# A change to a kernel

A Trainium2 kernel in raw Bass for eight cores. Each change is traced through the code before it is run; then its result is given, and at the end why.

## The inputs

From the reference program:

~~~python
D_MODEL = 1024
BATCH = 4
SEQ = 8192
DEPTH = 1
MEM_LEN = 256
MIX_WIDTH = D_MODEL
ATT_WIDTH = MIX_WIDTH // 2
CONV_WIDTH = MIX_WIDTH - ATT_WIDTH
ATT_HEADS = 4
ATT_HEAD_DIM = ATT_WIDTH // ATT_HEADS
QK_DIM = ATT_HEAD_DIM // 2
QK_TOTAL = ATT_HEADS * 2 * QK_DIM
CONV_GROUPS = 4
CONV_GROUP_DIM = CONV_WIDTH // CONV_GROUPS
CONV_KERNEL = 31
IN_COLS = 2 * QK_TOTAL + ATT_WIDTH + 2 * CONV_WIDTH
MEM_HEADS = 4
MEM_HEAD_DIM = D_MODEL // MEM_HEADS
D_FF = -(-8 * D_MODEL // (3 * 256)) * 256
Q_BLOCK = 128
LN_EPS = 1e-5
DEEPNORM_ALPHA = (2 * DEPTH) ** 0.25
DEEPNORM_BETA = (8 * DEPTH) ** -0.25
def setup_inputs(seed: int = 0) -> dict:
    key = jax.random.key(seed)
    ks = iter(jax.random.split(key, 40))
    def nrm(shape, scale):
        return jax.random.normal(next(ks), shape, jnp.float32) * scale
    def gain(shape):
        return 1.0 + nrm(shape, 0.02)
    L = DEPTH
    d = {}
    d["x"] = nrm((BATCH, SEQ, D_MODEL), 1.0)
    d["mem"] = nrm((BATCH, MEM_LEN, D_MODEL), 1.0)
    d["in_norm_g"] = gain((D_MODEL,))
    d["in_norm_b"] = nrm((D_MODEL,), 0.02)
    d["w_in"] = nrm((L, D_MODEL, IN_COLS), D_MODEL ** -0.5)
    d["lambda_q1"] = nrm((L, QK_DIM), 0.1)
    d["lambda_k1"] = nrm((L, QK_DIM), 0.1)
    d["lambda_q2"] = nrm((L, QK_DIM), 0.1)
    d["lambda_k2"] = nrm((L, QK_DIM), 0.1)
    d["subln_g"] = gain((L, ATT_HEAD_DIM))
    d["conv_w"] = nrm((L, CONV_KERNEL, CONV_WIDTH), CONV_KERNEL ** -0.5)
    d["conv_b"] = nrm((L, CONV_WIDTH), 0.02)
    d["conv_norm_g"] = gain((L, CONV_WIDTH))
    d["conv_norm_b"] = nrm((L, CONV_WIDTH), 0.02)
    d["w_pw"] = nrm((L, CONV_WIDTH, CONV_WIDTH), CONV_WIDTH ** -0.5)
    d["b_pw"] = nrm((L, CONV_WIDTH), 0.02)
    d["w_o"] = nrm((L, MIX_WIDTH, D_MODEL), DEEPNORM_BETA * MIX_WIDTH ** -0.5)
    d["ln1_g"] = gain((L, D_MODEL))
    d["ln1_b"] = nrm((L, D_MODEL), 0.02)
    d["w_q_mem"] = nrm((L, D_MODEL, D_MODEL), D_MODEL ** -0.5)
    d["w_kv_mem"] = nrm((L, D_MODEL, 2 * D_MODEL), D_MODEL ** -0.5)
    d["w_o_mem"] = nrm((L, D_MODEL, D_MODEL), DEEPNORM_BETA * D_MODEL ** -0.5)
    d["ln2_g"] = gain((L, D_MODEL))
    d["ln2_b"] = nrm((L, D_MODEL), 0.02)
    d["w_gate"] = nrm((L, D_MODEL, D_FF), D_MODEL ** -0.5)
    d["w_up"] = nrm((L, D_MODEL, D_FF), D_MODEL ** -0.5)
    d["w_down"] = nrm((L, D_FF, D_MODEL), DEEPNORM_BETA * D_FF ** -0.5)
    d["ln3_g"] = gain((L, D_MODEL))
    d["ln3_b"] = nrm((L, D_MODEL), 0.02)
    return d
~~~

## The kernel

This version passes the check below. Parts that the changes do not touch are left out, as marked.

~~~python
import math
from collections import namedtuple
from contextlib import ExitStack
import numpy as np
import ml_dtypes
import concourse.bass as bass
import concourse.mybir as mybir
from concourse.bass_utils import run_bass_kernel_spmd
F32 = mybir.dt.float32
BF16 = mybir.dt.bfloat16
AF = mybir.ActivationFunctionType
ALU = mybir.AluOpType
# ... lines 13 to 17 left out
NQT = 8
DFF = 2816
NFT = 22
MEM = 256
EPS = 1e-5
# ... lines 23 to 30 left out
C_CB, C_CNG, C_CNB, C_BPW, C_SUB, C_CW = 48, 52, 56, 60, 64, 65
NCOLP = 192
class Sig:
# ... lines 34 to 39 left out
    def mark(self, *key):
        self.n += self.step
        self.val[key] = self.n
        return self.sem, self.step
    def at(self, *key):
        return self.sem, self.val.get(key, 0) if self.filling else self.val[key]
    def now(self):
        return self.sem, self.n
# ... lines 48 to 54 left out
    def wait_ge(self, sem, val):
        if val > self.seen.get(id(sem), 0):
            self.seen[id(sem)] = val
            self.h.wait_ge(sem, val)
# ... lines 59 to 63 left out
    def mark(self):
        return self.off
    def reset(self, m):
        self.off = m
    def alloc(self, shape, dt):
        n = 1
        for s in shape[1:]:
            n *= s
        esz = 2 if dt == BF16 else 4
        size = (n * esz + 63) // 64 * 64
        assert self.off + size <= self.nbytes, ("SBUF arena overflow", self.off, size, self.nbytes)
        v = self.U[0:shape[0], self.off // 2:self.off // 2 + (n * esz) // 2]
        self.off += size
        if dt == F32:
            v = v.bitcast(F32)
        if len(shape) == 3:
            v = v.rearrange("p (a b) -> p a b", a=shape[1])
        elif len(shape) == 4:
            v = v.rearrange("p (a b c) -> p a b c", a=shape[1], b=shape[2])
        return v
UNITS = [(J, hh, G, m) for J in range(NQT) for hh in range(4) for G in range(J + 1) for m in range(8)]
NU = len(UNITS)
# ... lines 86 to 101 left out
def make_plan():
# ... lines 103 to 105 left out
    for J in range(NQT):
        u0, n = FIRST_OF[J, 0], 32 * (J + 1)
        parts = [(kd, a, b, p, np_) for kd, a, b, np_ in pieces_of(J + 1) for p in range(np_)] if J + 1 < NQT else []
        done = 0
# ... lines 110 to 142 left out
def iteration(it):
    m = it if it < NQT else None
    a = it - 1 if it else None
    if a is None:
        front = [("mtp", dt) for dt in range(8)] + [("kc", nt) for nt in range(8)] + [("vc", v) for v in range(4)]
        back = []
    else:
        front = [("fgu", a, ft) for ft in range(NFT)]
        back = [("fd", a, nh, s) for nh in range(2) for s in range(6)]
    out = []
    def fill(q, n):
        for _ in range(n):
            if q:
                out.append(q.pop(0))
    def mix(*s):
        if m is not None:
            out.append(s)
# ... lines 160 to 168 left out
    if a is None:
        fill(front, 8)
    for ct in range(1, 4):
        fill(front, 1)
        mix("glu", m, ct)
# ... lines 174 to 176 left out
    fill(front, 1)
    ffn("r3", a, 2, 3)
    if a:
# ... lines 180 to 191 stand in the diff
    fill(front, 1)
    mix("pw", m)
    fill(front, 1)
    mix("wo", m, 0, 0)
    mix("wo", m, 0, 1)
    fill(front, 2)
    mix("wo", m, 1, 0)
    mix("wo", m, 1, 1)
    for tb in range(4):
        mix("lns", m, 1, tb)
        fill(front, 1)
    for tb in range(4):
# ... lines 204 to 224 left out
    for tb in range(4):
# ... lines 226 to 228 left out
    for tb in range(4):
        mix("z", m, 2, tb)
    fill(back, len(back))
    for tb in range(4):
# ... lines 233 to 236 left out
MSLABS = []
FSLABS = []
# ... lines 239 to 248 left out
NM, NF = 17, 34
# ... lines 250 to 264 left out
def banks_of(s):
    k = s[0]
    if k in ("gluh", "glu"):
        b = 6 if k == "gluh" else 4 + 2 * (s[2] % 2)
        return [b, b + 1]
# ... lines 270 to 276 stand in the diff
        return [4 + s[2] % 4]
    if k == "pw" or k in ("wo", "om") and s[3] == 0:
        return [4, 5, 6, 7]
# ... lines 280 to 295 left out
BANK_PREV = {}
_held = {}
for _s in SCHED:
# ... lines 299 to 314 stand in the diff
    nc = bass.Bass("TRN2", target_bir_lowering=False)
    def din(name, shape, dt=F32):
        return nc.dram_tensor(name, list(shape), dt, kind="ExternalInput").ap()
    xkv = din("xkv", [SEQ, D])
    memd = din("mem", [MEM, D])
    w_in = din("w_in", [D, 2560])
    w_pw = din("w_pw", [512, 512])
    w_o = din("w_o", [D, D])
    w_q_mem = din("w_q_mem", [D, D])
    w_kv_mem = din("w_kv_mem", [D, 2 * D])
    w_o_mem = din("w_o_mem", [D, D])
    w_gate = din("w_gate", [D, DFF])
    w_up = din("w_up", [D, DFF])
    w_down = din("w_down", [DFF, D])
    colp_d = din("colp", [128, NCOLP])
    rowp_d = din("rowp", [8, D])
    lamv_d = din("lamv", [4, 64])
    ident_d = din("ident", [128, 128], BF16)
    dmask_d = din("dmask", [128, 128], BF16)
    kones_d = din("kones", [128, 128], BF16)
# ... lines 335 to 345 stand in the diff
        ARENA_BYTES = 212800
        U = st.enter_context(nc.sbuf_tensor("U", [128, ARENA_BYTES // 2], BF16))
        AR = Arena(U, ARENA_BYTES)
        PSt = [st.enter_context(nc.psum_tensor("PS%d" % i, [128, 1024], F32)) for i in range(4)]
        REG = [PSt[i // 2][:, (i % 2) * 512:(i % 2 + 1) * 512] for i in range(8)]
        def bank_bf(bk):
            return REG[bk].bitcast(BF16)
        colp = AR.alloc([128, NCOLP], F32)
        ident = AR.alloc([128, 128], BF16)
# ... lines 355 to 359 left out
        lamv = AR.alloc([128, 4, 64], F32)
        sc = AR.alloc([128, 16], F32)
        lamt = AR.alloc([128, 2, 64], F32)
        ones_bf = AR.alloc([128, 128], BF16)
# ... lines 364 to 400 left out
        gluT = AR.alloc([128, 4, 4, 160], BF16)
        nb = [AR.alloc([128, 4, 128], BF16) for _ in range(2)]
# ... lines 403 to 405 left out
        siluT = AR.alloc([128, 4, 512], BF16)
        cT = AR.alloc([128, 4, 512], BF16)
# ... lines 408 to 410 left out
        memT = AR.alloc([128, 8, MEM], BF16)
        AR.reset(cmark)
        PTc = [AR.alloc([128, 2, 512], BF16) for _ in range(2)]
# ... lines 414 to 421 stand in the diff
        nmr = AR.alloc([128, 4, 4], F32)
        stc = AR.alloc([128, 4, 6], F32)
        mvc = AR.alloc([128, 4, 4, 2], F32)
        vtc = AR.alloc([128, 4], F32)
# ... lines 426 to 428 left out
        xT = AR.alloc([128, 8, 640], BF16)
        R = [AR.alloc([128, 4, D], F32) for _ in range(2)]
        kcT = AR.alloc([128, 8, MEM], BF16)
# ... lines 432 to 437 stand in the diff
            if k == "gluh":
                return T.dve_glu.at(s[1], "h") if bk == 6 else T.act_glu.at(s[1], "h")
# ... lines 440 to 445 stand in the diff
            if k == "tp":
                return (T.act_tp if s[3] % 2 else T.dve_tp).at(*s[1:4])
            if k == "q":
# ... lines 449 to 493 left out
        def sp_phase_b(h, w):
# ... lines 495 to 505 left out
            def load_att(ck):
                h.dma_start(out=attT, in_=bass.AP(at_d.tensor, ck * 512, [
                    [NOWN, 128], [128 * NOWN, 4], [1, 512]])).then_inc(*T.atin.mark(ck))
            def load_rows(ck, li):
                for rb in range(2):
                    h.dma_start(out=gbt[li % 2][rb], in_=bass.AP(rowp_d.tensor, (2 * li + rb) * D,
                                                                 [[0, 128], [1, D]])).then_inc(
                        *(T.g1 if li % 2 else T.g0).mark(ck, li))
            w.wait_ge(*T.pe_pv.at(LASTU))
# ... lines 515 to 522 stand in the diff
                    if ring == "m" and i + NMS < len(MSLABS):
                        w.wait_ge(*slab_free(s))
                        load_m(i + NMS)
# ... lines 526 to 531 stand in the diff
                    for i in range(NFS):
                        load_f(i)
                    load_rows(0, 0)
                    load_rows(0, 1)
                elif k == "q" and s[2] == 7 and s[1] + 1 < NQT:
                    w.wait_ge(*T.pe_q.at(s[1], 7))
                    load_xT(s[1] + 1)
                elif k == "wo" and s[2:] == (1, 1) and s[1] + 1 < NQT:
                    w.wait_ge(*T.pe_res.at(s[1], 0, 1, 3))
# ... lines 541 to 552 left out
                                    in_=R[s[1] % 2]).then_inc(*T.out.mark(s[1]))
                elif s == ("mtp", 7):
                    w.wait_ge(*T.dve_mem.at("z", 1))
# ... lines 556 to 588 stand in the diff
                    w.wait_ge(*T.pool_ln.now())
                    h.tensor_scalar(out=vtl[:, 0:1], in0=mv[:, li, tb, 1:2], scalar1=EPS, scalar2=1.0, op0=ALU.add,
                                    op1=ALU.mult).then_inc(*T.pool_ln.mark("v", ck, li, tb))
                    w.wait_ge(*T.pool_ln.now())
                    h.tensor_tensor(out=mv[:, li, tb, 1:2], in0=vtl[:, 0:1], in1=mhalf[:, 0:1],
                                    op=ALU.pow).then_inc(*T.pool_ln.mark("rstd", ck, li, tb))
                    if li < 3 and tb % 2:
                        w.wait_ge(*T.pool_ln.now())
                        h.tensor_tensor(out=vtl[:, 1:2], in0=mv[:, li, tb, 0:1], in1=mv[:, li, tb, 1:2],
                                        op=ALU.mult).then_inc(*T.pool_ln.mark("mr", ck, li, tb))
                        w.wait_ge(*T.pool_ln.now())
                        h.tensor_scalar(out=nmr[:, li, tb:tb + 1], in0=vtl[:, 1:2], scalar1=-1.0, scalar2=0.0,
                                        op0=ALU.mult, op1=ALU.add).then_inc(*T.pool_ln.mark("nmr", ck, li, tb))
        def pe_phase_b(h, w, mm):
# ... lines 603 to 606 left out
            def gluh(m):
                w.wait_ge(*T.xtin.at(m))
                for pi, nm in ((0, "val"), (1, "gate")):
                    for ct in range(4):
                        w.wait_ge(*m_in(nm, m, ct // 2))
                        sl = cols256(mslab(nm, m, ct // 2))
                        for dt in range(8):
                            t = mm(REG[6 + pi][:, ct * 128:(ct + 1) * 128], sl[:, dt, (ct % 2) * 128:(ct % 2 + 1) * 128],
                                   xT[:, dt, 512:640], dt == 0, dt == 7)
                t.then_inc(*T.pe_glu.mark(m, "h"))
            def glu(m, ct):
                b = 4 + 2 * (ct % 2)
                for pi, nm in ((0, "val"), (1, "gate")):
                    w.wait_ge(*m_in(nm, m, ct // 2))
                    sl = cols256(mslab(nm, m, ct // 2))
                    for dt in range(8):
                        t = mm(REG[b + pi], sl[:, dt, (ct % 2) * 128:(ct % 2 + 1) * 128], xT[:, dt, 0:512], dt == 0,
# ... lines 624 to 644 stand in the diff
                w.wait_ge(*m_in("pw", m, 0))
                sl = rows512(mslab("pw", m, 0))
                for nt in range(4):
                    for ct in range(4):
                        w.wait_ge(*T.act_cn.at(m, ct))
                        t = mm(REG[4 + nt], sl[:, ct, nt * 128:(nt + 1) * 128], siluT[:, ct, :], ct == 0, ct == 3)
                    t.then_inc(*T.pe_pw.mark(m, nt))
            def out_proj(nm, m, li, nh, half):
                w.wait_ge(*m_in(nm, m, 2 * nh + half))
                sl = rows512(mslab(nm, m, 2 * nh + half))
                for tb in range(4):
# ... lines 656 to 666 left out
                    if half:
                        t.then_inc(*T.pe_res.mark(m, li, nh, tb))
                    elif tb == 3:
                        t.then_inc(*T.pe_half.mark(m, li, nh))
            def tp(ck, li, dt):
# ... lines 672 to 675 left out
                t.then_inc(*T.pe_tp.mark(ck, li, dt))
# ... lines 677 to 714 left out
            def fd(a, nh, s):
# ... lines 716 to 718 left out
                for tb in range(4):
# ... lines 720 to 723 left out
                    if s == 5:
                        t.then_inc(*T.pe_res.mark(a, 2, nh, tb))
                    elif tb == 3:
                        t.then_inc(*T.pe_fd.mark(a, nh, s))
            def mtp(dt):
# ... lines 729 to 732 left out
                t.then_inc(*T.pe_mem.mark("tp", dt))
            def kc(nt):
                w.wait_ge(*T.kvin.at("all"))
# ... lines 736 to 739 left out
                t.then_inc(*T.pe_mem.mark("kc", nt))
            def vcp(v):
# ... lines 742 to 745 left out
                t.then_inc(*T.pe_mem.mark("vc", v))
            w.wait_ge(*T.act_p.at(LASTU))
            w.wait_ge(*T.dve_oc.at(4 * NQT - 1, 2))
            w.wait_ge(*T.dve_ev.at("ft", NQT - 1, 3))
            for s in SCHED:
                k = s[0]
                take(s)
                if k == "gluh":
                    gluh(s[1])
                elif k == "glu":
# ... lines 756 to 761 stand in the diff
                    pw(s[1])
                elif k == "wo":
                    out_proj("wo", s[1], 0, s[2], s[3])
# ... lines 765 to 786 left out
        def act_phase_b(h, w):
            for s in SCHED:
                k = s[0]
# ... lines 790 to 796 stand in the diff
                    w.wait_ge(*T.pe_glu.at(m, ct))
                    if ct:
                        w.wait_ge(*(T.dve_glu.at(m, ct - 2) if ct > 1 else T.dve_glu.at(m, "h")))
                    elif m:
# ... lines 801 to 810 stand in the diff
                    m = s[1]
                    for nt in range(4):
                        w.wait_ge(*T.pe_pw.at(m, nt))
                        h.activation(out=cT[:, nt, :], in_=REG[4 + nt], func=AF.Identity,
                                     bias=colp[:, C_BPW + nt:C_BPW + nt + 1], scale=1.0).then_inc(
                            *T.act_pw.mark(m, nt))
                elif k == "z" and s[3] % 2:
                    ck, li, tb = s[1:4]
                    w.wait_ge(*T.pool_ln.at("nmr", ck, li, tb))
                    w.wait_ge(*zb_free(ck, li))
                    h.activation(out=zb[:, tb, :], in_=R[ck % 2][:, tb, :], func=AF.Identity,
                                 bias=nmr[:, li, tb:tb + 1], scale=mv[:, li, tb, 1:2]).then_inc(
                        *T.act_ln.mark("z", ck, li, tb))
                elif k == "tp" and s[3] % 2:
                    ck, li, dt = s[1:4]
                    w.wait_ge(*T.pe_tp.at(ck, li, dt))
                    g, b = (C_G1, C_B1) if li == 1 else (C_G2, C_B2)
                    h.activation(out=(xT[:, dt, 0:512] if li == 1 else xT2[:, dt, :]),
                                 in_=bank_bf(4 + dt % 4)[:, 0:512], func=AF.Identity,
                                 bias=colp[:, b + dt:b + dt + 1], scale=colp[:, g + dt:g + dt + 1]).then_inc(
                        *T.act_tp.mark(ck, li, dt))
                elif k == "q":
                    m, nt = s[1:3]
                    w.wait_ge(*T.pe_q.at(m, nt))
                    h.activation(out=qcT[:, nt, :], in_=REG[4 + nt % 4], func=AF.Identity,
                                 scale=1.0 / 16.0).then_inc(*T.act_q.mark(m, nt))
# ... lines 837 to 843 left out
                elif k == "den":
# ... lines 845 to 850 left out
                    h.activation(out=rinv, in_=REG[6], func=AF.Ln).then_inc(*T.act_ca.mark("ln", m, hh))
                    w.wait_ge(*T.act_ca.now())
                    h.activation(out=rinv, in_=rinv, func=AF.Exp, scale=-1.0).then_inc(*T.act_ca.mark("ri", m, hh))
                elif k == "fgu":
# ... lines 855 to 858 left out
                    h.activation(out=sg[ft % 2], in_=REG[2 * (ft % 2)], func=AF.Silu).then_inc(
                        *T.act_ffn.mark(a, ft))
                elif k == "kc":
                    nt = s[1]
                    w.wait_ge(*T.pe_mem.at("kc", nt))
                    h.activation(out=kcT[:, nt, :], in_=REG[2 + nt % 2][:, 0:MEM], func=AF.Copy).then_inc(
# ... lines 865 to 869 left out
        def dve_phase_b(h, w):
            def residual(ck, li, nh, bank0):
                for tb in range(4):
                    w.wait_ge(*T.pe_res.at(ck, li, nh, tb))
                    w.wait_ge(*T.dve_r3.at(ck, li, tb))
                    rv = R[ck % 2][:, tb, nh * 512:(nh + 1) * 512]
                    h.scalar_tensor_tensor(out=rv, in0=rv, scalar=ALPHA, in1=REG[bank0 + tb], op0=ALU.mult,
                                           op1=ALU.add).then_inc(*T.dve_res.mark(ck, li, nh, tb))
            def lns(ck, li, tb):
                w.wait_ge(*T.dve_res.now())
                w.wait_ge(*T.dve_ln.now())
                for half in range(2):
                    h.bn_stats(out=stt[:, tb, half, :], in_=R[ck % 2][:, tb, half * 512:(half + 1) * 512]).then_inc(
                        *T.dve_ln.mark("st", ck, li, tb, half))
                w.wait_ge(*T.dve_ln.now())
# ... lines 885 to 887 left out
            def r3(ck, li, tb):
# ... lines 889 to 893 left out
                else:
                    mu, rs = mv[:, li, tb, 0:1], mv[:, li, tb, 1:2]
                    w.wait_ge(*T.pool_ln.at("rstd", ck, li, tb))
                    if li < 3:
                        w.wait_ge(*(T.act_ln if tb % 2 else T.dve_ln).at("z", ck, li, tb))
                w.wait_ge(*(T.g1 if li % 2 else T.g0).at(ck, li))
                h.scalar_tensor_tensor(out=rv, in0=rv, scalar=mu, in1=gbt[li % 2][0], op0=ALU.subtract,
                                       op1=ALU.mult).then_inc(*T.dve_r3.mark("g", ck, li, tb))
                w.wait_ge(*T.dve_r3.now())
# ... lines 903 to 917 stand in the diff
                    w.wait_ge(*T.xmem.at("mem"))
                    w.wait_ge(*T.pe_pv.at(LASTU))
                    for j in range(2):
                        h.tensor_copy(out=zb[:, j, :], in_=R[1][:, j, :]).then_inc(*T.dve_mem.mark("z", j))
                elif k == "mtp":
                    w.wait_ge(*T.pe_mem.at("tp", s[1]))
                    h.tensor_copy(out=memT[:, s[1], :], in_=bank_bf(s[1] % 2)[:, 0:256]).then_inc(
                        *T.dve_mem.mark("memT", s[1]))
                elif k == "vc":
                    v = s[1]
                    w.wait_ge(*T.pe_mem.at("vc", v))
                    h.tensor_copy(out=vc[:, v % 2, (v // 2) * 512:(v // 2 + 1) * 512], in_=REG[2 + v % 2]).then_inc(
                        *T.dve_mem.mark("vc", v))
                elif k == "gluh":
                    m = s[1]
                    w.wait_ge(*T.act_glu.at(m, "h"))
                    if m:
                        w.wait_ge(*T.pe_res.at(m - 1, 1, 1, 3))
                    h.scalar_tensor_tensor(out=gluT.rearrange("p a b c -> p (a b) c")[:, :, 0:32],
                                           in0=tg[0].rearrange("p (a b) -> p a b", b=32), scalar=1.0,
                                           in1=REG[6].rearrange("p (a b) -> p a b", b=32),
                                           op0=ALU.add, op1=ALU.mult).then_inc(*T.dve_glu.mark(m, "h"))
                    if m == 0:
                        w.wait_ge(*T.dve_glu.now())
                        h.tensor_scalar(out=gluT[:, :, 0, 0:32], in0=gluT[:, :, 0, 0:32], scalar1=hmask[:, 0:1],
                                        scalar2=None, op0=ALU.mult).then_inc(*T.dve_glu.mark("done", m))
                    else:
                        T.dve_glu.val["done", m] = T.dve_glu.n
                elif k == "glu":
                    m, ct = s[1:3]
                    w.wait_ge(*T.act_glu.at(m, ct))
                    h.scalar_tensor_tensor(out=gluT[:, ct, :, 32:160],
# ... lines 950 to 961 stand in the diff
                        t = h.bn_aggr(out=mvc[:, ct, tb, :], in_=stc[:, tb, :])
                    t.then_inc(*T.dve_cn.mark("mv", m, ct))
                elif k == "cx":
                    m, ct = s[1:3]
                    g = 4 * m + ct - 2
                    if g >= 0:
# ... lines 968 to 974 stand in the diff
                elif k in ("wo", "om") and s[3]:
                    residual(s[1], 0 if k == "wo" else 1, s[2], 4)
                elif k == "fd" and s[3] == 5:
# ... lines 978 to 980 left out
                elif k == "z" and s[3] % 2 == 0:
                    ck, li, tb = s[1:4]
                    w.wait_ge(*T.pool_ln.at("rstd", ck, li, tb))
                    w.wait_ge(*zb_free(ck, li))
                    h.tensor_scalar(out=zb[:, tb, :], in0=R[ck % 2][:, tb, :], scalar1=mv[:, li, tb, 0:1],
                                    scalar2=mv[:, li, tb, 1:2], op0=ALU.subtract, op1=ALU.mult).then_inc(
                        *T.dve_ln.mark("z", ck, li, tb))
                elif k == "tp" and s[3] % 2 == 0:
                    ck, li, dt = s[1:4]
                    w.wait_ge(*T.pe_tp.at(ck, li, dt))
                    g, b = (C_G1, C_B1) if li == 1 else (C_G2, C_B2)
                    h.tensor_scalar(out=(xT[:, dt, 0:512] if li == 1 else xT2[:, dt, :]),
                                    in0=bank_bf(4 + dt % 4)[:, 0:512], scalar1=colp[:, g + dt:g + dt + 1],
                                    scalar2=colp[:, b + dt:b + dt + 1], op0=ALU.mult, op1=ALU.add).then_inc(
# ... lines 995 to 997 left out
                elif k in ("den", "pv1"):
# ... lines 999 to 1002 left out
                    h.tensor_tensor(out=caT[:, nt, :], in0=REG[6 if k == "pv1" else 7], in1=rinv,
                                    op=ALU.mult).then_inc(*T.dve_ca.mark(m, nt))
                elif k == "fgu":
# ... lines 1006 to 1008 left out
                    h.tensor_tensor(out=hT[:, ft, :], in0=sg[ft % 2], in1=REG[2 * (ft % 2) + 1],
                                    op=ALU.mult).then_inc(*T.dve_ffn.mark(a, ft))
# ... lines 1011 to 1014 left out
        LASTU = NU - 1
        def sp_program(h):
            w = Waits(h)
            h.dma_start(out=colp, in_=colp_d).then_inc(*T.const.mark("colp"))
            h.dma_start(out=ident, in_=ident_d).then_inc(*T.const.mark("ident"))
# ... lines 1020 to 1025 left out
            h.dma_start(out=lamv, in_=bass.AP(lamv_d.tensor, 0, [[0, 128], [64, 4], [1, 64]])).then_inc(
# ... lines 1027 to 1049 left out
            for u in range(-1, NU + 1):
                if u == LAST_OF[NQT - 1, 2] + 1:
                    w.wait_ge(*T.pe_piece.at("q", NQT - 1, 3))
                    w.wait_ge(*T.xsp.at(2 * NQT - 1))
# ... lines 1054 to 1059 left out
                    w.wait_ge(*T.pe_qk.at(LAST_OF[NQT - 1, 2]))
                    w.wait_ge(*T.wcast.at("all"))
# ... lines 1062 to 1073 left out
        def pool_program(h):
            w = Waits(h)
            h.memset(mhalf, -0.5).then_inc(*T.pool_init.mark("half"))
# ... lines 1077 to 1079 left out
            def rstd(s):
# ... lines 1081 to 1083 left out
                w.wait_ge(*T.pool_rs.now())
                h.tensor_scalar(out=vtmp[:, 0:1], in0=lnA[:, b, 1:2], scalar1=EPS, scalar2=1.0, op0=ALU.add,
                                op1=ALU.mult).then_inc(*T.pool_rs.mark("v", s))
                w.wait_ge(*T.pool_rs.now())
                h.tensor_tensor(out=lnA[:, b, 1:2], in0=vtmp[:, 0:1], in1=mhalf[:, 0:1], op=ALU.pow).then_inc(
                    *T.pool_rs.mark(s))
            def fin(J, hh):
                w.wait_ge(*T.dve_fin.at("ss", J, hh))
                w.wait_ge(*T.pool_fin.now())
                h.tensor_tensor(out=fg[:, 0, :], in0=frc[:, 0:8:2], in1=frc[:, 0:8:2], op=ALU.mult).then_inc(
                    *T.pool_fin.mark("a", J, hh))
                w.wait_ge(*T.pool_fin.now())
# ... lines 1096 to 1106 left out
            def cast(i):
                if i < NM:
                    nm, _, n = MSLABS[i]
                    dst = wsm_d[i]
                else:
                    nm, _, n = FSLABS[i - NM]
# ... lines 1113 to 1149 left out
        def pe_program(h):
            w = Waits(h)
            def mm(out, lhsT, rhs, start, stop):
                return h.matmul(out, lhsT=lhsT, rhs=rhs, start=start, stop=stop, skip_group_check=True)
# ... lines 1154 to 1233 left out
        def dve_phase_a(h, w):
# ... lines 1235 to 1298 left out
            def fill(u):
                for kd, a, b, p, n in PLAN[u]:
                    if p < n - 1:
                        continue
                    evac(kd, a, b)
                    if a + 1 < 2 * NQT and kd == "k":
                        s = 4 * (a + 1)
                        if b == 0:
                            ln_stats(s)
                        elif b == 1:
                            ln_stats(s + 1)
                            ln_apply(s)
                        elif b == 2:
                            ln_apply(s + 1)
                            ln_stats(s + 2)
                        else:
                            ln_stats(s + 3)
                            ln_apply(s + 2)
                    elif a + 1 < 2 * NQT and kd == "v" and b == 0:
                        ln_apply(4 * (a + 1) + 3)
# ... lines 1319 to 1341 left out
            def squares(J, hh):
                w.wait_ge(*T.dve_fin.now())
                h.tensor_tensor(out=Osq, in0=ft32, in1=ft32, op=ALU.mult).then_inc(*T.dve_fin.mark("sq", J, hh))
                w.wait_ge(*T.dve_fin.now())
                h.reduce_sum(out=fss, in_=Osq, axis=AX.X).then_inc(*T.dve_fin.mark("ss", J, hh))
            def scale(J, hh):
                w.wait_ge(*T.pool_fin.at(J, hh))
                if (J, hh) != (0, 0):
                    w.wait_ge(*T.pe_piece.at("ft", *((J, hh - 1) if hh else (J - 1, 3))))
# ... lines 1351 to 1353 left out
                t.then_inc(*T.dve_fin.mark("b", J, hh))
# ... lines 1355 to 1374 left out
        def act_phase_a(h, w):
            w.wait_ge(*T.dve_init.at("lsum"))
            h.activation(out=sc[:, 3:5], in_=sc[:, 1:3], func=AF.Exp).then_inc(*T.act_init.mark("lamexp"))
            w.wait_ge(*T.const.at("all"))
            for u in range(NU):
# ... lines 1380 to 1382 left out
                w.wait_ge(*T.pe_qk.at(u))
                if u >= 3:
                    w.wait_ge(*T.pe_pv.at(u - 3))
                h.activation(out=Pt[u % 3][:, :, q0:512],
                             in_=PSt[u % 2].rearrange("p (a b) -> p a b", a=2)[:, :, q0:512],
                             func=AF.Exp, bias=btab[:, bcol:bcol + 1], scale=1.0).then_inc(*T.act_p.mark(u))
# ... lines 1389 to 1403 left out
        def _(h):
            pe_program(h)
        @block.scalar
        def _(h):
            act_program(h)
        @block.vector
        def _(h):
            dve_program(h)
        @block.gpsimd
        def _(h):
            pool_program(h)
        @block.sync
        def _(h):
# ... lines 1417 to 1419 left out
def _consts(parity):
    bf = ml_dtypes.bfloat16
    ident = np.eye(128, dtype=np.float32).astype(bf)
# ... lines 1423 to 1441 left out
    return dict(ident=ident, dmask=dmask, kones=kones.astype(bf), qrows=qrows.reshape(128, -1).astype(bf),
                btab=bt.reshape(128, -1), hmask=hmask)
def kernel(x, mem, in_norm_g, in_norm_b, w_in, lambda_q1, lambda_k1, lambda_q2, lambda_k2,
# ... lines 1445 to 1451 left out
    colp = np.zeros((128, NCOLP), f32)
    colp[:, C_G0:C_G0 + 8] = colv(in_norm_g, 8)
    colp[:, C_B0:C_B0 + 8] = colv(in_norm_b, 8)
    colp[:, C_G1:C_G1 + 8] = colv(ln1_g[0], 8)
    colp[:, C_B1:C_B1 + 8] = colv(ln1_b[0], 8)
    colp[:, C_G2:C_G2 + 8] = colv(ln2_g[0], 8)
    colp[:, C_B2:C_B2 + 8] = colv(ln2_b[0], 8)
    colp[:, C_CB:C_CB + 4] = colv(conv_b[0], 4)
    colp[:, C_CNG:C_CNG + 4] = colv(conv_norm_g[0], 4)
    colp[:, C_CNB:C_CNB + 4] = colv(conv_norm_b[0], 4)
    colp[:, C_BPW:C_BPW + 4] = colv(b_pw[0], 4)
# ... lines 1463 to 1468 stand in the diff
    shared = dict(
        w_in=np.ascontiguousarray(np.asarray(w_in, f32)[0]), w_pw=np.ascontiguousarray(np.asarray(w_pw, f32)[0]),
        w_o=np.ascontiguousarray(np.asarray(w_o, f32)[0]), w_q_mem=np.ascontiguousarray(np.asarray(w_q_mem, f32)[0]),
        w_kv_mem=np.ascontiguousarray(np.asarray(w_kv_mem, f32)[0]),
# ... lines 1473 to 1479 stand in the diff
        xb = x[b].reshape(NBLK, 128, D)
        xp = np.zeros((NQT, 2, 4, 128, D), f32)
        for jb in range(32):
# ... lines 1483 to 1487 left out
        m.update(xkv=xp.reshape(SEQ, D),
# ... lines 1489 to 1501 left out
~~~

## The check

Each version is built for the chip and then run in the instruction-level simulator with its race detector on. The run must end, and the outputs must be finite and agree with the reference within bounds. A version can fail by a data race, a semaphore race, a deadlock, NaN or inf, wrong values, a read of memory that it has not written, or a refusal by the build. The simulator fills memory that was never written with NaN and refuses most reads of bytes that still belong to an earlier tile.

## Change 1, to the kernel above

~~~diff
--- before.py
+++ after.py
@@ -180,12 +180,12 @@
         out.append(("r3", a - 1, 3, 3))
     for ct in range(4):
         mix("conv", m, ct)
-        mix("cn", m, ct)
         fill(front, 1)
+        mix("cT", m, ct)
         if ct:
             mix("ct", m, ct - 1)
+        fill(front, 1)
         mix("cx", m, ct)
-        fill(front, 1)
     mix("ct", m, 3)
     for tb in range(4):
         mix("r3", m, 0, tb)
@@ -270,7 +270,9 @@
     if k == "conv":
         return [4 + s[2] % 2]
     if k == "ct":
-        return [6 + s[2] % 2]
+        return [7]
+    if k == "cT":
+        return [6]
     if k == "tp":
         return [4 + s[3] % 4]
     if k == "q":
@@ -299,16 +301,15 @@
     for _bk in banks_of(_s):
         BANK_PREV[_s, _bk] = _held.get(_bk)
         _held[_bk] = _s
-NDG = 62
 DMA_SIGS = ("const", "wk_in", "wv_in", "wq_in", "x0", "x1", "xsp", "at0", "at1", "xmem", "xin0", "xin1", "xtin", "atin",
-            "wcast", "kvin", "cbin", "m0", "m1", "m2", "m3", "f0", "f1", "f2", "f3", "g0", "g1", "out")
-PE_SIGS = ("pe_piece", "pe_qk", "pe_pv", "pe_mem", "pe_tp", "pe_glu", "pe_conv", "pe_ct", "pe_pw", "pe_res", "pe_half",
+            "wcast", "kvin", "cwin", "glw", "xc0", "xc1", "m0", "m1", "m2", "m3", "f0", "f1", "f2", "f3", "g0", "g1", "out")
+PE_SIGS = ("pe_piece", "pe_qk", "pe_pv", "pe_mem", "pe_tp", "pe_glu", "pe_conv", "pe_cT", "pe_ct", "pe_pw", "pe_res", "pe_half",
            "pe_fd", "pe_q", "pe_ca", "pe_gu")
 ACT_SIGS = ("act_init", "act_p", "act_mem", "act_ln", "act_tp", "act_glu", "act_cn", "act_pw", "act_q", "act_pc",
             "act_ca", "act_ffn")
 DVE_SIGS = ("dve_init", "dve_lnA", "dve_ev", "dve_oc", "dve_fin", "dve_mem", "dve_ln", "dve_tp", "dve_r3", "dve_glu",
             "dve_cn", "dve_res", "dve_ca", "dve_ffn")
-POOL_SIGS = ("pool_init", "pool_rs", "pool_fin", "pool_dg", "pool_cn", "pool_ln")
+POOL_SIGS = ("pool_init", "pool_rs", "pool_fin", "pool_cn", "pool_ln")
 SIG_NAMES = DMA_SIGS + PE_SIGS + ACT_SIGS + DVE_SIGS + POOL_SIGS
 Sigs = namedtuple("Sigs", SIG_NAMES)
 def build_program():
@@ -335,11 +336,13 @@
     qrows_d = din("qrows", [128, QTERM * 512], BF16)
     btab_d = din("btab", [128, 4 * NBT])
     hmask_d = din("hmask", [128, 1])
-    cbrow_d = din("cbrow", [1, 512])
+    id4_d = din("id4", [128, 32], BF16)
+    colw_d = din("colw", [128, 128])
     y = nc.dram_tensor("y", [NOWN, D], F32, kind="ExternalOutput").ap()
     xs_d = nc.dram_tensor("xs", [NQT, 128, 8, 512], BF16).ap()
     xh_d = nc.dram_tensor("xhs", [NQT, 128, 8, 128], BF16).ap()
     at_d = nc.dram_tensor("ats", [4, 128, NOWN], BF16).ap()
+    gl_d = nc.dram_tensor("gls", [512 * 640 + 8], BF16).ap()
     wsm_d = nc.dram_tensor("wsm", [NM, 128, 2048], BF16).ap()
     wsf_d = nc.dram_tensor("wsf", [NF, 128, 2048], BF16).ap()
     with ExitStack() as st:
@@ -414,8 +417,8 @@
         tg = [AR.alloc([128, 512], F32) for _ in range(2)]
         rinv = AR.alloc([128, 512], F32)
         sg = [AR.alloc([128, 512], F32) for _ in range(2)]
-        Dg = AR.alloc([128, NDG, 128], BF16)
-        cbr = AR.alloc([128, 512], BF16)
+        Xc = [AR.alloc([128, 4, 640], BF16) for _ in range(2)]
+        y32 = [AR.alloc([128, 512], F32) for _ in range(2)]
         vc = AR.alloc([128, 2, D], BF16)
         stt = AR.alloc([128, 4, 2, 6], F32)
         mv = AR.alloc([128, 4, 4, 2], F32)
@@ -432,6 +435,10 @@
         assert AR.off <= pmark2
         AR.reset(pmark2)
         xT2 = AR.alloc([128, 8, 512], BF16)
+        Wc = AR.alloc([128, 128, 32], BF16)
+        id4 = AR.alloc([128, 32], BF16)
+        colw = AR.alloc([128, 128], F32)
+        id32 = AR.alloc([128, 128], F32)
         T = Sigs(*[Sig(st.enter_context(nc.semaphore("s_" + n)), 16 if n in DMA_SIGS else 1) for n in SIG_NAMES])
         def bank_clear(s, bk):
             k = s[0]
@@ -440,6 +447,8 @@
             if k == "glu":
                 return (T.act_glu if bk % 2 else T.dve_glu).at(s[1], s[2])
             if k == "conv":
+                return T.act_cn.at("y32", s[1], s[2])
+            if k == "cT":
                 return T.dve_cn.at("n", s[1], s[2])
             if k == "ct":
                 return T.act_cn.at(s[1], s[2])
@@ -515,8 +524,18 @@
             w.wait_ge(*T.at0.at(4 * NQT - 2))
             w.wait_ge(*T.at1.at(4 * NQT - 1))
             load_att(0)
-            for p in (0, 32):
-                h.dma_start(out=tg[0][p:p + 1, :], in_=cbrow_d).then_inc(*T.cbin.mark("all"))
+            h.dma_start(out=id4, in_=id4_d).then_inc(*T.cwin.mark("id4"))
+            h.dma_start(out=colw, in_=colw_d).then_inc(*T.cwin.mark("all"))
+            def spread(m, ct):
+                w.wait_ge(*T.glw.at(m, ct))
+                g = 4 * m + ct
+                if g > 1:
+                    w.wait_ge(*T.pe_conv.at((g - 2) // 4, (g - 2) % 4))
+                else:
+                    w.wait_ge(*T.dve_init.at("xc"))
+                for j in range(4):
+                    h.dma_start(out=Xc[ct % 2][32 * j:32 * j + 32], in_=bass.AP(gl_d.tensor, ct * 128 * 640 + j, [
+                        [640, 32], [32 * 640, 4], [1, 640]])).then_inc(*(T.xc1 if ct % 2 else T.xc0).mark(m, ct))
             for s in SCHED:
                 k = s[0]
                 for ring, i in slabs_ended(s):
@@ -526,6 +545,18 @@
                     elif ring == "f" and i + NFS < len(FSLABS):
                         w.wait_ge(*slab_free(s))
                         load_f(i + NFS)
+                if k == "glu":
+                    m, ct = s[1:3]
+                    w.wait_ge(*T.dve_glu.at("done", m))
+                    w.wait_ge(*T.dve_glu.at(m, ct))
+                    if m:
+                        w.wait_ge(*(T.xc1 if ct % 2 else T.xc0).at(m - 1, ct))
+                    h.dma_start(out=bass.AP(gl_d.tensor, ct * 128 * 640, [[640, 128], [1, 640]]),
+                                in_=gluT[:, ct].rearrange("p a b -> p (a b)")).then_inc(*T.glw.mark(m, ct))
+                    if ct in (1, 2):
+                        spread(m, ct - 1)
+                elif k == "conv" and s[2] < 2:
+                    spread(s[1], s[2] + 2)
                 if s == ("vc", 3):
                     w.wait_ge(*T.pe_mem.at("vc", 3))
                     w.wait_ge(*T.wcast.at("all"))
@@ -556,33 +587,17 @@
                     load_x(1)
             w.wait_ge(*T.out.at(NQT - 1))
         def pool_phase_b(h, w):
-            def diagonals(g, part):
-                ct = g % 4
-                for t in range(8 * part, min(8 * part + 8, 31)):
-                    o = h.tensor_scalar(out=Dg[:, (g % 2) * 31 + t, :], in0=ident,
-                                        scalar1=colp[:, C_CW + ct * 31 + t:C_CW + ct * 31 + t + 1], scalar2=0.0,
-                                        op0=ALU.mult, op1=ALU.add)
-                o.then_inc(*T.pool_dg.mark(g, part))
-            w.wait_ge(*T.pe_pv.at(LASTU))
-            for g in range(2):
-                for part in range(4):
-                    diagonals(g, part)
             for s in SCHED:
                 k = s[0]
-                if k == "cn":
+                if k == "cT":
                     m, ct = s[1:3]
                     w.wait_ge(*T.dve_cn.at("mv", m, ct))
                     w.wait_ge(*T.pool_cn.now())
-                    h.tensor_scalar(out=vtc, in0=mvc[:, ct, :, 1], scalar1=4.0 * EPS, scalar2=1.0, op0=ALU.add,
+                    h.tensor_scalar(out=vtc, in0=mvc[:, ct, :, 1], scalar1=EPS, scalar2=1.0, op0=ALU.add,
                                     op1=ALU.mult).then_inc(*T.pool_cn.mark("v", m, ct))
                     w.wait_ge(*T.pool_cn.now())
                     h.tensor_tensor(out=mvc[:, ct, :, 1], in0=vtc, in1=mhalf, op=ALU.pow).then_inc(
                         *T.pool_cn.mark(m, ct))
-                    g = 4 * m + ct + 2
-                    if g < 4 * NQT:
-                        w.wait_ge(*T.pe_conv.at(m, ct))
-                        for part in range(4):
-                            diagonals(g, part)
                 elif k == "lns":
                     ck, li, tb = s[1:4]
                     w.wait_ge(*T.dve_ln.at("mv", ck, li, tb))
@@ -624,21 +639,26 @@
                                dt == 7)
                 t.then_inc(*T.pe_glu.mark(m, ct))
             def conv(m, ct):
-                g = 4 * m + ct
-                w.wait_ge(*T.dve_glu.at("done", m))
-                w.wait_ge(*T.dve_glu.at(m, ct))
-                w.wait_ge(*T.dve_init.at("cb"))
+                w.wait_ge(*(T.xc1 if ct % 2 else T.xc0).at(m, ct))
+                w.wait_ge(*T.dve_init.at("wc"))
+                for t4 in range(8):
+                    for gi in range(4):
+                        t = mm(REG[4 + ct % 2][32 * gi:32 * gi + 32, :].rearrange("p (a b) -> p a b", a=4),
+                               Wc[:, (4 * ct + gi) * 8 + t4, :],
+                               Xc[ct % 2][:, gi, :].rearrange("p (a b) -> p a b", a=4)[:, :, 2 + 4 * t4:130 + 4 * t4],
+                               t4 == 0, t4 == 7)
+                t.then_inc(*T.pe_conv.mark(m, ct))
+            def conv_tokens(m, ct):
+                w.wait_ge(*T.act_cn.at("y32", m, ct))
+                w.wait_ge(*T.dve_init.at("id32"))
                 for tb in range(4):
-                    o = REG[4 + ct % 2][:, tb * 128:(tb + 1) * 128]
-                    mm(o, ones_bf, cbr[:, ct * 128:(ct + 1) * 128], True, False)
-                    for t in range(31):
-                        w.wait_ge(*T.pool_dg.at(g, t // 8))
-                        o2 = mm(o, gluT[:, ct, tb, 2 + t:2 + t + 128], Dg[:, (g % 2) * 31 + t, :], False, t == 30)
-                o2.then_inc(*T.pe_conv.mark(m, ct))
+                    t = h.transpose(out=REG[6][:, tb * 128:(tb + 1) * 128], in_=y32[ct % 2][:, tb * 128:(tb + 1) * 128],
+                                    identity=id32)
+                t.then_inc(*T.pe_cT.mark(m, ct))
             def conv_T(m, ct):
                 w.wait_ge(*T.dve_cn.at("n", m, ct))
                 for tb in range(4):
-                    t = h.transpose(out=bank_bf(6 + ct % 2)[:, tb * 128:(tb + 1) * 128], in_=nb[ct % 2][:, tb, :],
+                    t = h.transpose(out=bank_bf(7)[:, tb * 128:(tb + 1) * 128], in_=nb[ct % 2][:, tb, :],
                                     identity=ident)
                 t.then_inc(*T.pe_ct.mark(m, ct))
             def pw(m):
@@ -756,6 +776,8 @@
                     glu(s[1], s[2])
                 elif k == "conv":
                     conv(s[1], s[2])
+                elif k == "cT":
+                    conv_tokens(s[1], s[2])
                 elif k == "ct":
                     conv_T(s[1], s[2])
                 elif k == "pw":
@@ -790,7 +812,8 @@
                 if k == "gluh":
                     m = s[1]
                     w.wait_ge(*T.pe_glu.at(m, "h"))
-                    w.wait_ge(*(T.dve_glu.at(m - 1, 3) if m else T.dve_init.at("cb")))
+                    if m:
+                        w.wait_ge(*T.dve_glu.at(m - 1, 3))
                     h.activation(out=tg[0], in_=REG[7], func=AF.Tanh, scale=0.5).then_inc(*T.act_glu.mark(m, "h"))
                 elif k == "glu":
                     m, ct = s[1:3]
@@ -801,10 +824,18 @@
                         w.wait_ge(*T.dve_glu.at(m - 1, 2))
                     h.activation(out=tg[(ct + 1) % 2], in_=REG[5 + 2 * (ct % 2)], func=AF.Tanh, scale=0.5).then_inc(
                         *T.act_glu.mark(m, ct))
+                elif k == "conv":
+                    m, ct = s[1:3]
+                    w.wait_ge(*T.pe_conv.at(m, ct))
+                    if 4 * m + ct > 1:
+                        w.wait_ge(*T.pe_cT.at(m if ct > 1 else m - 1, (ct + 2) % 4))
+                    h.activation(out=y32[ct % 2], in_=REG[4 + ct % 2], func=AF.Identity,
+                                 bias=colp[:, C_CB + ct:C_CB + ct + 1], scale=0.5).then_inc(
+                        *T.act_cn.mark("y32", m, ct))
                 elif k == "ct":
                     m, ct = s[1:3]
                     w.wait_ge(*T.pe_ct.at(m, ct))
-                    h.activation(out=siluT[:, ct, :], in_=bank_bf(6 + ct % 2)[:, 0:512], func=AF.Silu,
+                    h.activation(out=siluT[:, ct, :], in_=bank_bf(7)[:, 0:512], func=AF.Silu,
                                  bias=colp[:, C_CNB + ct:C_CNB + ct + 1],
                                  scale=colp[:, C_CNG + ct:C_CNG + ct + 1]).then_inc(*T.act_cn.mark(m, ct))
                 elif k == "pw":
@@ -903,15 +934,14 @@
                 h.scalar_tensor_tensor(out=rv, in0=rv, scalar=rs, in1=gbt[li % 2][1], op0=ALU.mult,
                                        op1=ALU.add).then_inc(*T.dve_r3.mark(ck, li, tb))
             w.wait_ge(*T.pe_pv.at(LASTU))
-            w.wait_ge(*T.cbin.at("all"))
-            h.memset(cbr, 0.0).then_inc(*T.dve_init.mark("cb0"))
-            w.wait_ge(*T.dve_init.now())
-            for p in (0, 32):
-                h.tensor_scalar(out=cbr[p:p + 1, :], in0=tg[0][p:p + 1, :], scalar1=2.0, scalar2=None,
-                                op0=ALU.mult).then_inc(*T.dve_init.mark("cb1", p))
-            w.wait_ge(*T.dve_init.now())
-            h.scalar_tensor_tensor(out=cbr[32:33, :], in0=tg[0][32:33, :], scalar=2.0, in1=cbr[32:33, :], op0=ALU.mult,
-                                   op1=ALU.subtract).then_inc(*T.dve_init.mark("cb"))
+            w.wait_ge(*T.cwin.at("all"))
+            w.wait_ge(*T.dve_fin.now())
+            for b in range(2):
+                h.memset(Xc[b], 0.0).then_inc(*T.dve_init.mark("xc"))
+            h.tensor_copy(out=id32, in_=ident).then_inc(*T.dve_init.mark("id32"))
+            h.tensor_tensor(out=Wc, in0=colw.unsqueeze(2).broadcast_to([128, 128, 32]),
+                            in1=id4.unsqueeze(1).broadcast_to([128, 128, 32]), op=ALU.mult).then_inc(
+                *T.dve_init.mark("wc"))
             for s in SCHED:
                 k = s[0]
                 if k == "mz":
@@ -950,12 +980,12 @@
                                            in0=tg[(ct + 1) % 2].rearrange("p (a b) -> p a b", a=4), scalar=1.0,
                                            in1=REG[4 + 2 * (ct % 2)].rearrange("p (a b) -> p a b", a=4),
                                            op0=ALU.add, op1=ALU.mult).then_inc(*T.dve_glu.mark(m, ct))
-                elif k == "cn":
+                elif k == "cT":
                     m, ct = s[1:3]
-                    w.wait_ge(*T.pe_conv.at(m, ct))
+                    w.wait_ge(*T.pe_cT.at(m, ct))
                     w.wait_ge(*T.dve_cn.now())
                     for tb in range(4):
-                        h.bn_stats(out=stc[:, tb, :], in_=REG[4 + ct % 2][:, tb * 128:(tb + 1) * 128]).then_inc(
+                        h.bn_stats(out=stc[:, tb, :], in_=REG[6][:, tb * 128:(tb + 1) * 128]).then_inc(
                             *T.dve_cn.mark("st", m, ct, tb))
                     w.wait_ge(*T.dve_cn.now())
                     for tb in range(4):
@@ -968,7 +998,7 @@
                         w.wait_ge(*T.pe_ct.at(g // 4, g % 4))
                     w.wait_ge(*T.pool_cn.at(m, ct))
                     for tb in range(4):
-                        t = h.tensor_scalar(out=nb[ct % 2][:, tb, :], in0=REG[4 + ct % 2][:, tb * 128:(tb + 1) * 128],
+                        t = h.tensor_scalar(out=nb[ct % 2][:, tb, :], in0=REG[6][:, tb * 128:(tb + 1) * 128],
                                             scalar1=mvc[:, ct, tb, 0:1], scalar2=mvc[:, ct, tb, 1:2],
                                             op0=ALU.subtract, op1=ALU.mult)
                     t.then_inc(*T.dve_cn.mark("n", m, ct))
@@ -1463,6 +1493,10 @@
     colp[:, C_SUB] = np.asarray(subln_g[0], f32)
     cw = np.asarray(conv_w[0], f32)
     colp[:, C_CW:C_CW + 124] = cw.reshape(31, 4, 128).transpose(2, 1, 0).reshape(128, 124)
+    cw32 = np.zeros((32, 512), f32)
+    cw32[:31] = cw
+    colw = np.ascontiguousarray(cw32.reshape(8, 4, 16, 32).transpose(1, 3, 2, 0).reshape(128, 128))
+    id4 = np.tile(np.eye(32, dtype=f32), (4, 1)).astype(ml_dtypes.bfloat16)
     rowp = np.stack([np.asarray(v, f32).reshape(D) for v in
                      (in_norm_g, in_norm_b, ln1_g[0], ln1_b[0], ln2_g[0], ln2_b[0], ln3_g[0], ln3_b[0])])
     lamv = np.stack([np.asarray(v, f32).reshape(64) for v in (lambda_q1, lambda_k1, lambda_q2, lambda_k2)])
@@ -1473,7 +1507,7 @@
         w_o_mem=np.ascontiguousarray(np.asarray(w_o_mem, f32)[0]),
         w_gate=np.ascontiguousarray(np.asarray(w_gate, f32)[0]), w_up=np.ascontiguousarray(np.asarray(w_up, f32)[0]),
         w_down=np.ascontiguousarray(np.asarray(w_down, f32)[0]),
-        colp=colp, rowp=np.ascontiguousarray(rowp), cbrow=np.asarray(conv_b[0], f32).reshape(1, 512), lamv=np.ascontiguousarray(lamv))
+        colp=colp, rowp=np.ascontiguousarray(rowp), id4=id4, colw=colw, lamv=np.ascontiguousarray(lamv))
     in_maps = []
     for core in range(8):
         b, par = core // 2, core % 2
~~~

### Trace

1. The hunks, in order.
- `iteration`: "cn" goes; "cT" is added after a `fill`, before "ct" of ct-1; "cx" moves after a second `fill`.
- `banks_of`: "ct" to bank 7, "cT" to bank 6, "conv" stays on 4/5.
- Signals: `cbin`, `pool_dg` out; `cwin`, `glw`, `xc0`, `xc1`, `pe_cT` in.
- DRAM: `cbrow` out; `id4`, `colw`, and scratch `gl_d` of 512*640+8 bf16 in.
- SBUF: `Dg`, `cbr` out; `Xc`, `y32` in; `Wc`, `id4`, `colw`, `id32` after `xT2`.
- `bank_clear`: conv clears on `act_cn "y32"`, cT on `dve_cn "n"`.
- SP: loads `id4`, `colw`; stores `gluT` to `gl_d`; `spread` reads it four times, shifted, into `Xc`.
- Pool: diagonals gone; EPS no longer times 4.
- PE: conv over K=128 with 32-column tiles; fp32 transposes; `conv_T` in bank 7.
- ACT: "conv" evacuates to `y32`; gluh loses a wait.
- DVE: the setup of `cbr` becomes that of `Xc`, `id32`, `Wc`; statistics and "cx" read bank 6.
- Host: packing of `id4`, `colw`.

2. Space. Removed: `Dg` 62*128*2 = 15872 and `cbr` 1024, together 16896. Added there: `Xc` 2*5120 = 10240, `y32` 4096, together 14336. That part shrinks by 2560. After `xT2`: 8192 + 64 + 512 + 512 = 9280. The other allocations are left out, so the total against 212800 cannot be formed.

3. Are `id4`, `colw`, `Wc`, `Xc` safe over phase A bytes? SP issues its loads after `T.at0.at(4 * NQT - 2)` and `T.at1.at(4 * NQT - 1)`, the last attention stores. DVE waits `cwin.at("all")`, value 32 with two DMAs, so both must be complete, then `dve_fin.now()`. Closed for the names that are printed.

4. Weights. `cw32.reshape(8,4,16,32).transpose(1,3,2,0)` gives partition 32j+c and column cg*8+t4. `conv` uses `Wc[:, (4*ct+gi)*8+t4, :]`, with cg = 4ct+gi. Partition 32j+c holds channel 32gi+c shifted by j, and the window starts at 2+4*t4, so the tap is 4*t4+j, as before. Tap 31 has weight zero. The doubled glu is undone by `scale=0.5`, which matches plain EPS and an unscaled bias. Closed by arithmetic.

5. PE legality. Each output starts at partition 0, 32, 64 or 96, 32 columns of weights, 512 fp32 in one bank. Each `t4 == 0` clears only its own quadrant; the Trainium skill's PSUM page says the zero region is bank times quadrants written. The transpose is fp32 in, fp32 out in bank 6. Legal.

6. Banks and buffers. For ct 2 and 3, conv(ct) reaches bank 4+ct%2 after the y32 copy of ct-2 has drained it; `y32[ct%2]` is rewritten after `pe_cT` of ct-2, with (ct+2)%4 giving 2 and 3 of m-1 for ct 0 and 1. Bank 6 is cleared by `dve_cn "n"`, the last "cx" tensor_scalar. Bank 7 is cleared by `act_cn.at(m, ct)`. The wait gluh lost covered only the `tg[0]` staging, which is gone too.

7. Deadlock? For m=0, SP walks glu 0..3, then conv 0. spread(0,0) comes at glu 1, spread(0,1) at glu 2, spread(0,2) and spread(0,3) at conv 0 and 1, waiting `pe_conv(0,0)` and `pe_conv(0,1)`; of the spreads those need only xc(0,0) and xc(0,1), already issued. For m=1, the store waits on xc(0,ct), issued earlier. No cycle.

8. The `glw` semaphore, by hand. At glu(0,0): store S0, mark gives `glw` 16. SP then waits `dve_glu.at(0, 1)`, which says nothing of S0's landing. At glu(0,1): store S1, mark 32. Then `spread(0, 0)`: `w.wait_ge(*T.glw.at(m, ct))` waits for 16. Is S0 known to be complete when S1 is issued? No line waits on `glw` between. The Trainium skill's DMA page states that each engine posts its own +1, that two DMAs in flight on one semaphore can fill each other's count, and that completion is not FIFO per issuing engine. So value 16 can be reached with some of S1's increments in place of S0's. The semaphore race stands. Middle: glu 2 issues S2 (48), then spread(0,1) waits 32. At conv 0: spread(0,2) waits 48 after S3 (64) is out. Only the wait for 64 is exact.

9. `xc0`/`xc1`: four DMAs per key; the conv waits for the fourth value, and spread(m,ct+2) waits `pe_conv(m,ct)` first. No intermediate wait is shared here.

10. Reach of `spread`. Rows are 640 long from offset j, so the last row of ct runs j elements into ct+1. For (0,0), j=1: 1+31*640+3*20480+639 = 81920, the first element S1 writes. Is the read ordered with S1? The wait is for 16, not 32, so no: a data race on the same pair, one instruction after the wait.

11. The tail. For ct=3, j=3, the last index is 327682; `gl_d` has 327688, so it is in bounds, but nothing writes from 327680 on. Does the conv use it? t4=7 takes columns 30..157; flat 480+157 = 637, and 245760+3+19840+61440+637 = 327680. It is used, with weight zero, and NaN times zero is NaN. That is a further fault, reached at spread(0,3), which reads it first.

12. Weighing. Nothing found is refused by the build. Three faults stand: the shared `glw` count at the first spread, the unordered read of 81920 just after it, and the unwritten tail at spread(0,3). The ambiguous wait is first in program order and holds for every chunk, since S1 is always issued without a wait on S0. The forecast is a semaphore race on `glw`, with the data race on `gl_d` the nearest alternative and NaN after that.

Verdict before the run: it fails with a semaphore race (chance of passing: 4 in 100).

### Result

The version failed with a semaphore race.

~~~text
SemaphoreRace: SP (I-38087) waits for semaphore $117 s_glw >= 16, which can be met by SP (I-38079) (incremented it to 16) and also by SP (I-38086) (incremented it to 32): on hardware the wait may pass after either.
~~~

## Trying a fix

Step 8 found it: I-38079 is S0 and I-38086 is S1, both on `s_glw`, and I-38087 is the wait for 16 in `spread(0, 0)`. Each store needs a count that no other open store shares. The faults of steps 10 and 11 need reads that stay inside their rows.

~~~diff
--- before.py
+++ after.py
@@ -303,5 +303,5 @@
         _held[_bk] = _s
 DMA_SIGS = ("const", "wk_in", "wv_in", "wq_in", "x0", "x1", "xsp", "at0", "at1", "xmem", "xin0", "xin1", "xtin", "atin",
-            "wcast", "kvin", "cwin", "glw", "xc0", "xc1", "m0", "m1", "m2", "m3", "f0", "f1", "f2", "f3", "g0", "g1", "out")
+            "wcast", "kvin", "cwin", "glw0", "glw1", "xc0", "xc1", "m0", "m1", "m2", "m3", "f0", "f1", "f2", "f3", "g0", "g1", "out")
 PE_SIGS = ("pe_piece", "pe_qk", "pe_pv", "pe_mem", "pe_tp", "pe_glu", "pe_conv", "pe_cT", "pe_ct", "pe_pw", "pe_res", "pe_half",
            "pe_fd", "pe_q", "pe_ca", "pe_gu")
@@ -528,5 +528,5 @@
             h.dma_start(out=colw, in_=colw_d).then_inc(*T.cwin.mark("all"))
             def spread(m, ct):
-                w.wait_ge(*T.glw.at(m, ct))
+                w.wait_ge(*(T.glw1 if ct % 2 else T.glw0).at(m, ct))
                 g = 4 * m + ct
                 if g > 1:
@@ -535,6 +535,6 @@
                     w.wait_ge(*T.dve_init.at("xc"))
                 for j in range(4):
-                    h.dma_start(out=Xc[ct % 2][32 * j:32 * j + 32], in_=bass.AP(gl_d.tensor, ct * 128 * 640 + j, [
-                        [640, 32], [32 * 640, 4], [1, 640]])).then_inc(*(T.xc1 if ct % 2 else T.xc0).mark(m, ct))
+                    h.dma_start(out=Xc[ct % 2][32 * j:32 * j + 32, :, 0:640 - j], in_=bass.AP(gl_d.tensor, ct * 128 * 640 + j, [
+                        [640, 32], [32 * 640, 4], [1, 640 - j]])).then_inc(*(T.xc1 if ct % 2 else T.xc0).mark(m, ct))
             for s in SCHED:
                 k = s[0]
@@ -553,5 +553,6 @@
                         w.wait_ge(*(T.xc1 if ct % 2 else T.xc0).at(m - 1, ct))
                     h.dma_start(out=bass.AP(gl_d.tensor, ct * 128 * 640, [[640, 128], [1, 640]]),
-                                in_=gluT[:, ct].rearrange("p a b -> p (a b)")).then_inc(*T.glw.mark(m, ct))
+                                in_=gluT[:, ct].rearrange("p a b -> p (a b)")).then_inc(
+                        *(T.glw1 if ct % 2 else T.glw0).mark(m, ct))
                     if ct in (1, 2):
                         spread(m, ct - 1)
~~~

S2 follows the wait for S0, and S3 the wait for S1, so each parity has one open store. With `640 - j` elements no read leaves its row; the last j columns of `Xc` keep the memset's zeros, and column 637 for j=3 meets only the zero tap. The cost is one more semaphore. The remaining risk is a phase A overlap in left-out lines, such as `tg[0]` after the lost wait in gluh, which weighs less than the closed faults. Chance of passing: 80 in 100.

The patched version passed the check.

The run confirms the patch as a whole, though the patched version was not run on a chip. It cures the fault: at each wait one store is in flight on the awaited semaphore. It keeps the overlap of one store with the next and gives up one more semaphore. No run tested the `640 - j` hunk alone, so the faults it answers rest on arithmetic. The lost wait in gluh brought no message.

## Why change 1 failed

The deciding rule is on the Trainium skill's DMA page: a DMA's completion is up to 16 separate increments, and two DMAs in flight on one semaphore let a wait pass before the first has landed. Before the change no store stood here: PE read `gluT` itself, behind the waits on `dve_glu`. That page records stale data from this on trn2, so a run on a chip could load `Xc` from old or unwritten bytes of `gl_d`.

The trace in hindsight. The forecast was right, and step 8 decided it.

One detail of step 10 is false: the read that reaches 81920 is not one instruction after the wait, since `spread` puts its wait on `dve_init` and the j=0 read, which ends at 81919, before the j=1 read. The unordered read itself stands.

The failing run settles only step 8; it stopped there, so steps 10 and 11 were not run. Both recount: 1 + 19840 + 61440 + 639 = 81920, the first element of S1, and 245760 + 3 + 19840 + 61440 + 637 = 327680, the first unwritten element, read by the conv. The patched version has neither fault: no read goes past the last element that its own store writes, which is 81919 for S0 and 327679 for S3. Step 2 could form no total, its other sizes being left out.

To carry over. When several DMAs count on one semaphore, take each wait and list the DMAs beyond the count it awaits. Each of them must be ordered after the wait, or after the completion of the DMAs that the wait counts; give one that is ordered after neither a separate semaphore.
